# Two-layer transformer trunk with gated FFNs, attention mixers and per-layer embedding gates

A Trainium2 kernel in Tile, and a series of changes to it. Each change is traced through the code, then its result is given.

Two 128-token tiles `h[0]` and `h[1]` stay in SBUF through two layers of FFN, attention mixer, FFN and embedding gate. Each projection splits activations and weights into high and low F32R parts and accumulates three passes per K block in a PSUM bank. The gain-scaled, transposed activation is built once by `Act.fin`, and `inv_rms` supplies the row scale from ScalarE square sums and a short Newton chain. In the mixers the `heads_T` transposes are queued in `pend` and issued by `flush`, so that most of them fall inside later projections, while `attend` scores units four ahead of the value products. Semaphores and slots come from the framework, which follows the reads and writes of each tile in code order; the opening section fixes engine order with `manual_schedule`.

## The inputs

The reference program's inputs, by name, type and shape:

~~~text
x: float32 [1, 256, 1024]
p: float32 [2, 1, 256, 256]
norm_g: float32 [2, 8, 1024]
ffn_wi: float32 [2, 2, 1024, 5632]
ffn_wo: float32 [2, 2, 2816, 1024]
ple_proj: float32 [2, 256, 1024]
ple_gate: float32 [2, 1024, 1024]
a_wqkv: float32 [1, 1024, 4608]
a_wo: float32 [1, 512, 1024]
b_wqkv: float32 [1, 1024, 1536]
b_wo: float32 [1, 1024, 1024]
b_sink: float32 [1, 16]
c_wqkv: float32 [0, 1024, 3072]
c_wo: float32 [0, 1024, 1024]
c_rpb: float32 [0, 16, 15, 31]
~~~

## The kernel

This version passes the check below.

~~~python
from contextlib import ExitStack
import concourse.bass as bass
import concourse.tile as tile
from concourse import mybir
from concourse.masks import make_identity
from concourse._compat import with_exitstack
F32 = mybir.dt.float32
F32R = mybir.dt.float32r
I32 = mybir.dt.int32
AF = mybir.ActivationFunctionType
ALU = mybir.AluOpType
P = 128
D = 1024
KT = D // P
DFF = 2816
NJ = DFF // 256
DH = 64
EPS = 1e-6
LO = 512
WARM = 9
PASSES = ((0, 0), (0, 1), (1, 0))
@with_exitstack
def trunk_kernel(ctx, tc, x, p, norm_g, ffn_wi, ffn_wo, ple_proj, ple_gate, a_wqkv, a_wo,
                 b_wqkv, b_wo, b_sink, rope, mask_a, mask_b, out):
    nc = tc.nc
    pool = lambda name, bufs, **kw: ctx.enter_context(tc.tile_pool(name=name, bufs=bufs, **kw))
    const = pool("const", 1)
    stat = pool("stat", 8)
    raws = pool("raws", 4)
    wts = pool("wts", 9)
    hgs = pool("hgs", 1)
    m4 = pool("m4", 11)
    w2 = pool("w2", 12)
    ps_y = pool("ps_y", 4, space=bass.MemoryType.PSUM)
    ps_a = pool("ps_a", 2, space=bass.MemoryType.PSUM)
    ps_t = pool("ps_t", 2, space=bass.MemoryType.PSUM)
    ident = const.tile([P, P], F32, name="ident")
    make_identity(nc, ident)
    h = [const.tile([P, D], F32, name=f"h{t}") for t in range(2)]
    def small():
        return stat.tile([P, 1], F32, name="small", tag="small", bufs=40)
    def w2_tile(shape, dt=F32):
        return w2.tile(shape, dt, name="w2t", tag="w2t")
    def m4_tile(shape, dt=F32):
        return m4.tile(shape, dt, name="m4t", tag="m4t")
    def bank(which, shape=(P, 512)):
        pl = {"y": ps_y, "a": ps_a, "t": ps_t}[which]
        return pl.tile(list(shape), F32, name=f"ps{which}", tag=f"ps{which}")
    def split(dst_hi, dst_lo, src):
        nc.scalar.copy(dst_hi, src)
        nc.vector.tensor_tensor(dst_lo, src, dst_hi.bitcast(F32), ALU.subtract)
    def weight(loads, later=False):
        raw = raws.tile([P, 1024], F32, name="raw", tag="raw")
        w = wts.tile([P, 2, 1024], F32R, name="w", tag="w")
        for dst, src in loads:
            nc.sync.dma_start(dst(raw), src)
        def halves():
            for i in range(0, 1024, 512):
                split(w[:, 0, i:i + 512], w[:, 1, i:i + 512], raw[:, i:i + 512])
            return w
        if later:
            return halves
        nc.scalar.copy(w[:, 0, :], raw)
        for i in range(0, 1024, LO):
            nc.vector.tensor_tensor(w[:, 1, i:i + LO], raw[:, i:i + LO], w[:, 0, i:i + LO].bitcast(F32), ALU.subtract)
        return w
    def weight_kt2(src, c, cols, later=False):
        n = len(cols)
        wd = 512 // n
        v = src[c * 256:(c + 1) * 256, :].rearrange("(kt p) f -> p kt f", p=P)
        return weight([
            (lambda r, i=i: r.rearrange("p (kt f) -> p kt f", kt=2)[:, :, i * wd:(i + 1) * wd],
             v[:, :, c0:c0 + wd]) for i, c0 in enumerate(cols)], later)
    def weight_rows(src, k):
        return weight([(lambda r: r, src[k * P:(k + 1) * P, :])])
    def inv_rms(parts, factor):
        k = 256.0 / (3.0 * factor)
        accs = []
        for a in parts:
            junk = w2_tile([P, 512])
            s = small()
            nc.scalar.activation(junk, a, AF.Square, scale=k / 32.0, accum_out=s)
            accs.append(s)
        v, z0, t0, z1, t1, q, r = [small() for _ in range(7)]
        ts = nc.gpsimd.tensor_scalar
        ts(v, accs[0], accs[1], EPS * k * k, ALU.add, ALU.add)
        ts(z0.bitcast(I32), v.bitcast(I32), -0.5, 1597463007.0 - 2.0 ** 31, ALU.mult, ALU.add)
        ts(t0, z0, z0, v, ALU.mult, ALU.mult)
        ts(z1, t0, -3.0, z0, ALU.add, ALU.mult)
        ts(t1, z1, z1, v, ALU.mult, ALU.mult)
        ts(q, t1, -40.0 / 3.0, t1, ALU.add, ALU.mult)
        ts(r, q, 80.0, z1, ALU.add, ALU.mult)
        return r
    def load_g(row):
        gb = const.tile([P, D], F32, name="gb", tag="gb", bufs=2)
        nc.sync.dma_start(gb, norm_g[row // 8, row % 8:row % 8 + 1, :].partition_broadcast(P))
        return gb
    class Act:
        def __init__(self, t, row):
            self.t, self.row, self.T, self._rstd = t, row, None, None
        def fin(self):
            if self.T is not None:
                return
            t = self.t
            self.T = hgs.tile([P, 2, D], F32R, name=f"hgT{t}", tag=f"hgT{t}")
            hgs_ = []
            for q in range(2):
                pt = bank("t")
                for k in range(4):
                    kk = 4 * q + k
                    nc.tensor.transpose(pt[:, k * P:(k + 1) * P], h[t][:, kk * P:(kk + 1) * P], ident)
                hg = w2_tile([P, 4, P])
                nc.vector.tensor_tensor(hg, pt.rearrange("p (k q) -> p k q", k=4),
                                        gcol[:, 4 * q:4 * q + 4, self.row].unsqueeze(2).broadcast_to([P, 4, P]), ALU.mult)
                hgs_.append(hg)
            for q, hg in enumerate(hgs_):
                qs = slice(q * 512, (q + 1) * 512)
                split(self.T[:, 0, qs], self.T[:, 1, qs], hg.rearrange("p k q -> p (k q)"))
        @property
        def rstd(self):
            if self._rstd is None:
                hh = h[self.t]
                self._rstd = inv_rms([hh[:, 0:512], hh[:, 512:1024]], 1.0)
            return self._rstd
    def boundary(t, y, gb, factor, row):
        yg = []
        for i in range(2):
            g = w2_tile([P, 512])
            nc.vector.tensor_tensor(g, y[i], gb[:, i * 512:(i + 1) * 512], ALU.mult)
            yg.append(g)
        r = inv_rms(y, factor)
        for i in range(2):
            s = slice(i * 512, (i + 1) * 512)
            nc.vector.scalar_tensor_tensor(h[t][:, s], yg[i], r, h[t][:, s], ALU.mult, ALU.add)
        if row is not None:
            return Act(t, row)
    def lhs(a, hl, k):
        return a.T[:, hl, k * P:(k + 1) * P]
    def nothing():
        pass
    def proj(ps, a, ws, mid=nothing, part=range(4), hi_first=False):
        a.fin()
        if hi_first:
            order = [(kk, 0) for kk in range(8)] + [(kk, n) for kk in range(8) for n in (1, 2)]
            for i, (kk, n) in enumerate(order):
                xh, wh = PASSES[n]
                nc.tensor.matmul(ps, lhs(a, xh, kk), ws[kk // 2][:, wh, (kk % 2) * 512:(kk % 2 + 1) * 512],
                                 start=(i == 0), stop=(i == 23))
            return
        for c in part:
            for k in range(2):
                for n, (xh, wh) in enumerate(PASSES):
                    nc.tensor.matmul(ps, lhs(a, xh, 2 * c + k), ws[c][:, wh, k * 512:(k + 1) * 512],
                                     start=(c == 0 and k == 0 and n == 0), stop=(c == 3 and k == 1 and n == 2))
            if c == 1:
                mid()
    def rowprods(y, lhsf, ws, first=True, last=True, tail=2, after=None):
        n = len(ws)
        tail = min(tail, n) if last else 0
        def one(k, half):
            for i, (xh, wh) in enumerate(PASSES):
                nc.tensor.matmul(y[half], lhsf(k, xh), ws[k][:, wh, half * 512:(half + 1) * 512],
                                 start=(first and k == 0 and i == 0), stop=(last and k == n - 1 and i == 2))
        for k in range(n - tail):
            for half in range(2):
                one(k, half)
            if after:
                after(k)
        for half in range(2):
            for k in range(n - tail, n):
                one(k, half)
    def ffn(acts, wi, wo, g_row, row, nxt, first=None):
        w1, w2s, sus, uT, y, fps = {}, {}, {}, {}, {}, {}
        if first:
            w1[0] = first[0]
        def f1(t, j, mid=nothing, part=range(4)):
            if j not in w1:
                w1[j] = [weight_kt2(wi, c, (j * 256, DFF + j * 256)) for c in range(4)]
            if 0 in part:
                fps[t] = bank("a")
            ps = fps[t]
            proj(ps, acts[t], w1[j], mid, part, first is not None and t == 0 and j == 0)
            if 3 not in part:
                return
            su = w2_tile([P, 2, 256])
            nc.scalar.activation(su[:, 0, :], ps[:, 0:256], AF.Silu, scale=acts[t].rstd)
            nc.vector.scalar_tensor_tensor(su[:, 1, :], ps[:, 256:512], acts[t].rstd, su[:, 0, :],
                                           ALU.mult, ALU.mult)
            sus[t, j] = su
        def tr(t, j):
            su = sus.pop((t, j))
            pt = bank("t")
            for f in range(2):
                nc.tensor.transpose(pt[:, f * P:(f + 1) * P], su[:, 1, f * P:(f + 1) * P], ident)
            u = w2_tile([P, 2, 256], F32R)
            split(u[:, 0, :], u[:, 1, :], pt[:, 0:256])
            uT[t, j] = u
        def f2(t, j):
            if j not in w2s:
                w2s[j] = [weight_rows(wo, 2 * j + f) for f in range(2)]
            if j == 0:
                y[t] = [bank("y") for _ in range(2)]
            u = uT.pop((t, j))
            rowprods(y[t], lambda f, hl: u[:, hl, f * P:(f + 1) * P], w2s[j], j == 0, j == NJ - 1)
        f1(0, 0)
        f1(0, 1, acts[1].fin)
        if first:
            first[1].close()
        tr(0, 0)
        f1(1, 0)
        tr(0, 1)
        f2(0, 0)
        f1(1, 1)
        tr(1, 0)
        f2(1, 0)
        for j in range(2, NJ - 1):
            f1(0, j)
            tr(1, j - 1)
            f1(1, j)
            tr(0, j)
            f2(0, j - 1)
            f2(1, j - 1)
            if j == 2:
                gb = load_g(g_row)
                if first:
                    load_tokens([rp[:, t, :] for t in range(2)], rope)
        j = NJ - 1
        f1(0, j)
        tr(1, j - 1)
        f2(0, j - 1)
        tr(0, j)
        f1(1, j, part=(0, 1))
        f2(0, j)
        a0 = boundary(0, y[0], gb, 0.5, row)
        f1(1, j, part=(2, 3))
        f2(1, j - 1)
        nxt()
        tr(1, j)
        a0.fin()
        f2(1, j)
        a1 = boundary(1, y[1], gb, 0.5, row)
        return [a0, a1]
    rp = const.tile([P, 2, 32], F32, name="rp")
    def rope_(q, t, nh):
        v = q.rearrange("p (h d) -> p h d", d=DH)
        rt = w2_tile([P, 2, 8, 16])
        cc = rp[:, t, 0:16].unsqueeze(1).broadcast_to([P, nh, 16])
        sn = rp[:, t, 16:24].unsqueeze(1).broadcast_to([P, nh, 8])
        sp = rp[:, t, 24:32].unsqueeze(1).broadcast_to([P, nh, 8])
        a, b = rt[:, 0, 0:nh, :], rt[:, 1, 0:nh, :]
        nc.vector.tensor_tensor(b[:, :, 0:8], v[:, :, 8:16], sn, ALU.mult)
        nc.vector.tensor_tensor(b[:, :, 8:16], v[:, :, 0:8], sp, ALU.mult)
        nc.vector.tensor_tensor(a, v[:, :, 0:16], cc, ALU.mult)
        nc.vector.tensor_tensor(v[:, :, 0:16], a, b, ALU.add)
    def neg_scaled(a):
        r = small()
        nc.vector.tensor_scalar(r, a.rstd, -0.125, None, ALU.mult)
        return r
    def heads_T(src, dst, t, n):
        pt = bank("t")
        for i in range(n):
            nc.tensor.transpose(pt[:, i * P:(i + 1) * P], src[:, i * P:(i + 1) * P], ident)
        nc.scalar.copy(dst, pt[:, 0:n * P].rearrange("p (n q) -> p n q", n=n))
    def pv_out(o_ps, oT, slot):
        split(oT[:, 0, slot, :], oT[:, 1, slot, :], o_ps[:, 0:P])
    def transpose_p(sm_of, kts):
        pt = bank("t")
        for i, a in enumerate(kts):
            nc.tensor.transpose(pt[:, i * P:(i + 1) * P], sm_of(a), ident)
        pT = w2_tile([P, 4, P])
        nc.scalar.copy(pT, pt.rearrange("p (n q) -> p n q", n=4))
        return pT
    def out_proj(t, oTs, ws, y):
        rowprods(y, lambda k, hl: oTs[k // 4][:, hl, k % 4, :], ws)
    def mixer_a(acts, gb, row):
        msk = const.tile([P, 2, 512], F32, name="msk", tag="msk")
        nc.sync.dma_start(msk, mask_a.rearrange("(t p) k -> p t k", p=P))
        ns = {}
        def nscale(t):
            if t not in ns:
                ns[t] = neg_scaled(acts[t])
            return ns[t]
        V = {}
        qT, kT = {}, {}
        pend = []
        def flush():
            while pend:
                pend.pop()()
        def block(kind, g):
            ws = [weight_kt2(a_wqkv[0], c, ((kind * 3 + g) * 512,)) for c in range(4)]
            if kind == 2:
                dst = V[g] = m4_tile([P, 2, 512])
            else:
                dst = (qT, kT)[kind][g] = m4_tile([P, 4, 256])
            def one(t, mid=flush):
                ps = bank("a")
                proj(ps, acts[t], ws, mid)
                if kind == 2:
                    nc.scalar.activation(dst[:, t, :], ps, AF.Copy, scale=acts[t].rstd)
                    return
                q = w2_tile([P, 512])
                nc.scalar.activation(q, ps, AF.Copy, scale=nscale(t) if kind == 0 else acts[t].rstd)
                rope_(q, t, 8)
                pend.append(lambda: heads_T(q, dst[:, :, t * P:(t + 1) * P], t, 4))
            return one
        def scores(t, hd):
            rows = slice(64 * (hd % 2), 64 * (hd % 2) + 64)
            pr = hd // 2
            s = bank("y")
            qs = slice(t * P, (t + 1) * P)
            for g, (c0, ks) in enumerate(((0, slice(0, 256)), (256, qs), (384, qs))):
                n = ks.stop - ks.start
                nc.tensor.matmul(s[:, c0:c0 + n], qT[g][rows, pr, qs], kT[g][rows, pr, ks], start=True, stop=True)
            sm = w2_tile([P, 512])
            mn, den, rd = small(), small(), small()
            nc.vector.tensor_tensor_reduce(sm, s, msk[:, t, :], 1.0, 3e38, ALU.add, ALU.min, accum_out=mn)
            nc.scalar.activation(sm, sm, AF.Exp, scale=-1.0, bias=mn, accum_out=den)
            nc.vector.reciprocal(rd, den)
            nc.vector.tensor_scalar(sm, sm, rd, None, ALU.mult)
            return sm
        oT, o_ps = {}, {}
        pTs = {}
        def trans(t, hd):
            sm = sms.pop((t, hd))
            pTs[t, hd] = transpose_p(lambda i: sm[:, i * P:(i + 1) * P], range(4))
        def values(t, hd):
            pT = pTs.pop((t, hd))
            if hd % 2 == 0:
                o_ps[t] = bank("a")
            rows = slice(64 * (hd % 2), 64 * (hd % 2) + 64)
            for i, (g, kt) in enumerate(((0, 0), (0, 1), (1, t), (2, t))):
                nc.tensor.matmul(o_ps[t][rows, 0:P], V[g][:, kt, hd * DH:(hd + 1) * DH], pT[:, i, :],
                                 start=(i == 0), stop=(i == 3))
            if hd == 0:
                oT[t] = m4_tile([P, 2, 4, P], F32R)
            if hd % 2 == 1:
                pv_out(o_ps[t], oT[t], hd // 2)
        b0 = block(2, 0)
        b0(0)
        b1 = block(2, 1)
        b1(0, acts[1].fin)
        b0(1)
        b1(1)
        for g in range(3):
            for kind in range(2):
                b = block(kind, g)
                b(0)
                b(1)
        b = block(2, 2)
        b(0)
        sms = {}
        units = [(t, hd) for t in range(2) for hd in range(8)]
        def score(n):
            if n < len(units):
                sms[units[n]] = scores(*units[n])
        b(1, lambda: [score(n) for n in range(2)])
        return attend(units, score, trans, values, 2,
                      [lambda k=k: weight_rows(a_wo[0], k) for k in range(4)],
                      lambda t: [oT[t]], gb, row)
    def attend(units, score, trans, values, done, wload, oTs, gb, row, flush=nothing):
        ahead = 4
        for n in range(done, ahead):
            score(n)
        trans(*units[0])
        res, ws = [], []
        def finish(t):
            if not ws:
                ws.extend(f() for f in wload)
            y = [bank("y") for _ in range(2)]
            out_proj(t, oTs(t), ws, y)
            res.append(boundary(t, y, gb, 1.0, row))
        for n, u in enumerate(units):
            score(n + ahead)
            if n == 1:
                flush()
            if n + 1 < len(units):
                trans(*units[n + 1])
            values(*u)
            if n == 8:
                finish(0)
        res[0].fin()
        finish(1)
        return res
    def mixer_b(acts, gb, row):
        msk = const.tile([P, 2, 512], F32, name="msk", tag="msk")
        nc.sync.dma_start(msk[:, :, 0:256], mask_b.rearrange("(t p) k -> p t k", p=P))
        nsk = const.tile([P, 16], F32, name="nsk")
        nc.sync.dma_start(nsk, b_sink[0:1, :].partition_broadcast(P))
        nc.vector.tensor_scalar(nsk, nsk, -1.0, None, ALU.mult)
        ns = {}
        def nscale(t):
            if t not in ns:
                ns[t] = neg_scaled(acts[t])
            return ns[t]
        V = m4_tile([P, 2, 256])
        kT = m4_tile([P, 2, 256])
        qT = [m4_tile([P, 4, 256]) for _ in range(2)]
        pend = []
        def flush():
            while pend:
                pend.pop()()
        def kv_block():
            ws = [weight_kt2(b_wqkv[0], c, (1024,)) for c in range(4)]
            def one(t, mid=flush):
                ps = bank("a")
                proj(ps, acts[t], ws, mid)
                k = w2_tile([P, 512])
                nc.scalar.activation(k[:, 0:256], ps[:, 0:256], AF.Copy, scale=acts[t].rstd)
                nc.scalar.activation(V[:, t, :], ps[:, 256:512], AF.Copy, scale=acts[t].rstd)
                rope_(k[:, 0:256], t, 4)
                pend.append(lambda: heads_T(k, kT[:, :, t * P:(t + 1) * P], t, 2))
            return one
        def q_block(a):
            ws = [weight_kt2(b_wqkv[0], c, (a * 512,)) for c in range(4)]
            def one(t, mid=flush):
                ps = bank("a")
                proj(ps, acts[t], ws, mid)
                q = w2_tile([P, 512])
                nc.scalar.activation(q.rearrange("p (i u d) -> p u i d", u=2, d=DH),
                                     ps.rearrange("p (u i d) -> p u i d", u=2, d=DH),
                                     AF.Copy, scale=nscale(t))
                rope_(q, t, 8)
                pend.append(lambda: heads_T(q, qT[a][:, :, t * P:(t + 1) * P], t, 4))
            return one
        def scores(t, un):
            a, ih, u = un // 4, un // 2 % 2, un % 2
            s = bank("y")
            sm = w2_tile([P, 2, 257])
            mn = stat.tile([P, 2], F32, name="pair", tag="pair", bufs=12)
            den = stat.tile([P, 2], F32, name="pair", tag="pair", bufs=12)
            rd = stat.tile([P, 2], F32, name="pair", tag="pair", bufs=12)
            rows = slice(64 * u, 64 * u + 64)
            hd0 = 8 * a + 4 * u + 2 * ih
            for i in range(2):
                nc.tensor.matmul(s[:, i * 256:(i + 1) * 256], qT[a][rows, 2 * ih + i, t * P:(t + 1) * P],
                                 kT[rows, a, :], start=True, stop=True)
            nc.vector.tensor_copy(sm[:, :, 256], nsk[:, hd0:hd0 + 2])
            for i in range(2):
                nc.vector.tensor_tensor_reduce(sm[:, i, 0:256], s[:, i * 256:(i + 1) * 256], msk[:, t, 0:256], 1.0,
                                               nsk[:, hd0 + i:hd0 + i + 1], ALU.add, ALU.min,
                                               accum_out=mn[:, i:i + 1])
                nc.scalar.activation(sm[:, i, :], sm[:, i, :], AF.Exp, scale=-1.0, bias=mn[:, i:i + 1],
                                     accum_out=den[:, i:i + 1])
            nc.vector.reciprocal(rd, den)
            for i in range(2):
                nc.vector.tensor_scalar(sm[:, i, 0:256], sm[:, i, 0:256], rd[:, i:i + 1], None, ALU.mult)
            return sm
        oT, o_ps = {}, {}
        pTs = {}
        def trans(t, un):
            sm = sms.pop((t, un))
            pTs[t, un] = transpose_p(lambda n: sm[:, n // 2, (n % 2) * P:(n % 2 + 1) * P], range(4))
        def values(t, un):
            a, ih, u = un // 4, un // 2 % 2, un % 2
            pT = pTs.pop((t, un))
            if u == 0:
                o_ps[t] = bank("a")
            kv = 2 * a + u
            for i in range(2):
                for kt in range(2):
                    nc.tensor.matmul(o_ps[t][64 * u:64 * u + 64, i * P:(i + 1) * P], V[:, kt, kv * DH:(kv + 1) * DH],
                                     pT[:, 2 * i + kt, :], start=(kt == 0), stop=(kt == 1))
            if un % 4 == 0:
                oT[t, a] = m4_tile([P, 2, 4, P], F32R)
            if u == 1:
                o = oT[t, a]
                split(o[:, 0, 2 * ih:2 * ih + 2, :].rearrange("p n q -> p (n q)"),
                      o[:, 1, 2 * ih:2 * ih + 2, :].rearrange("p n q -> p (n q)"), o_ps[t][:, 0:256])
        def wo_pair(k):
            a, i = divmod(k, 4)
            r0 = (8 * a + i) * DH
            return weight([(lambda r, u=u: r[64 * u:64 * u + 64, :], b_wo[0, r0 + 256 * u:r0 + 256 * u + 64, :])
                           for u in range(2)])
        b0 = kv_block()
        b0(0)
        b1 = q_block(0)
        b1(0, acts[1].fin)
        b0(1)
        b1(1)
        b = q_block(1)
        b(0)
        units = [(t, un) for t in range(2) for un in range(8)]
        sms = {}
        def score(n):
            if n < len(units):
                sms[units[n]] = scores(*units[n])
        def mid():
            flush()
            for n in range(2):
                score(n)
        b(1, mid)
        return attend(units, score, trans, values, 2, [lambda k=k: wo_pair(k) for k in range(8)],
                      lambda t: [oT[t, 0], oT[t, 1]], gb, row, flush)
    def emb_load(layer):
        pin = w2_tile([P, 2, 256])
        load_tokens([pin[:, t, :] for t in range(2)], p[layer, 0])
        def prep():
            pt = bank("t")
            for k in range(2):
                for t in range(2):
                    c0 = k * 256 + t * P
                    nc.tensor.transpose(pt[:, c0:c0 + P], pin[:, t, k * P:(k + 1) * P], ident)
            pT = m4_tile([P, 2, 512], F32R)
            split(pT[:, 0, :], pT[:, 1, :], pt)
            return pT
        return prep
    def emb(layer, pT):
        ws = [weight_rows(ple_proj[layer], k) for k in range(2)]
        e = []
        for t in range(2):
            et = m4_tile([P, D])
            for i in range(2):
                ps = bank("a")
                for k in range(2):
                    for n, (xh, wh) in enumerate(PASSES):
                        nc.tensor.matmul(ps, pT[:, xh, k * 256 + t * P:k * 256 + (t + 1) * P],
                                         ws[k][:, wh, i * 512:(i + 1) * 512],
                                         start=(k == 0 and n == 0), stop=(k == 1 and n == 2))
                nc.scalar.activation(et[:, i * 512:(i + 1) * 512], ps, AF.Copy, scale=0.5)
            e.append(et)
        return e
    def ple(acts, e, layer, gb, row):
        ws, res = [], []
        for t in range(2):
            acts[t].fin()
            if not ws:
                ws = [weight_rows(ple_gate[layer], k) for k in range(8)]
            z = [bank("y") for _ in range(2)]
            if t == 0:
                rowprods(z, lambda k, hl: lhs(acts[0], hl, k), ws,
                         after=lambda k: acts[1].fin() if k == 5 else None)
            else:
                rowprods(z, lambda k, hl: lhs(acts[1], hl, k), ws, tail=2 if row is not None else 8,
                         after=lambda k: res[0].fin() if k == 5 and row is not None else None)
            r = small()
            nc.vector.tensor_scalar(r, acts[t].rstd, 0.5, None, ALU.mult)
            vs = []
            for i in range(2):
                s = slice(i * 512, (i + 1) * 512)
                th = w2_tile([P, 512])
                nc.scalar.activation(th, z[i], AF.Tanh, scale=r)
                nc.vector.scalar_tensor_tensor(e[t][:, s], th, 1.0, e[t][:, s], ALU.add, ALU.mult)
                vs.append(e[t][:, s])
            res.append(boundary(t, vs, gb, 1.0, row))
            if row is None:
                store_tokens(t)
        return res
    def load_tokens(dsts, src):
        v = src.rearrange("(m r) d -> r m d", r=4)
        for t in range(2):
            for s in range(2):
                nc.sync.dma_start(dsts[t][64 * s:64 * s + 64, :], v[2 * t + s])
    def store_tokens(t):
        v = out[0].rearrange("(m r) d -> r m d", r=4)
        for i in range(2):
            for s in range(2):
                c = slice(i * 512, (i + 1) * 512)
                nc.sync.dma_start(v[2 * t + s][:, c], h[t][64 * s:64 * s + 64, c])
    v = x[0].rearrange("(m r) d -> r m d", r=4)
    gall = m4_tile([16, D])
    nc.sync.dma_start(gall, norm_g.rearrange("l n d -> (l n) d"))
    for i in range(2):
        for r in range(2):
            nc.sync.dma_start(h[0][64 * r:64 * r + 64, i * 512:(i + 1) * 512], v[r][:, i * 512:(i + 1) * 512])
    first = [weight_kt2(ffn_wi[0, 0], c, (0, DFF), later=True) for c in range(4)]
    for r in range(2):
        nc.sync.dma_start(h[1][64 * r:64 * r + 64, :], v[2 + r])
    gcol = const.tile([P, KT, 16], F32, name="gcol")
    acts = [Act(t, 0) for t in range(2)]
    E = mybir.EngineType
    start = ExitStack()
    start.enter_context(tc.manual_schedule(engines={E.PE}))
    with tc.manual_schedule(engines={E.DVE, E.Activation}):
        warm = small()
        nc.vector.memset(warm, 0.0)
        nc.scalar.activation(warm, warm, AF.Silu)
        pw = bank("a")
        for i in range(WARM):
            nc.tensor.matmul(pw[:, 0:P], ident, ident, start=True, stop=True)
        pt = bank("t")
        for k in range(KT):
            nc.tensor.transpose(pt[:, 16 * k:16 * k + 16], gall[:, k * P:(k + 1) * P], ident[0:16, 0:16])
        nc.vector.tensor_copy(gcol.rearrange("p k n -> p (k n)"), pt[:, 0:16 * KT])
        acts[0].fin()
        first = [f() for f in first]
        acts[0].rstd
    for layer in range(2):
        b = 8 * layer
        acts = ffn(acts, ffn_wi[layer, 0], ffn_wo[layer, 0], b + 1, b + 2, nothing, None if layer else (first, start))
        acts = (mixer_a if layer == 0 else mixer_b)(acts, load_g(b + 3), b + 4)
        box = []
        prep = emb_load(layer)
        acts = ffn(acts, ffn_wi[layer, 1], ffn_wo[layer, 1], b + 5, b + 6,
                   lambda: box.append(emb(layer, prep())))
        acts = ple(acts, box[0], layer, load_g(b + 7), b + 8 if layer == 0 else None)
_INS = ['x', 'p', 'norm_g', 'ffn_wi', 'ffn_wo', 'ple_proj', 'ple_gate', 'a_wqkv', 'a_wo', 'b_wqkv', 'b_wo', 'b_sink']
_OUT = (1, 256, 1024)
def _tables():
    import numpy as np
    n = 256
    pos = np.arange(n, dtype=np.float32)
    inv = np.float32(500000.0) ** (-np.arange(0, 16, 2, dtype=np.float32) / np.float32(16))
    ang = pos[:, None] * inv[None, :].astype(np.float32)
    c, s = np.cos(ang).astype(np.float32), np.sin(ang).astype(np.float32)
    rope = np.concatenate([c, c, -s, s], axis=1)
    order = np.concatenate([np.arange(r, n, 4) for r in range(4)])
    rel = order[None, :] - order[:, None]
    big = np.float32(1e30)
    zero = np.float32(0.0)
    own = np.stack([np.arange(128) + 128 * (i // 128) for i in range(n)])
    orel = np.take_along_axis(rel, own, axis=1)
    ma = np.concatenate([
        np.where(np.abs(rel) <= 64, zero, big),
        np.where((orel % 4 == 0) & (np.abs(orel) <= 256), zero, big),
        np.where((orel % 16 == 0) & (np.abs(orel) <= 1024), zero, big)], axis=1).astype(np.float32)
    mb = np.where(np.abs(rel) <= 128, zero, big).astype(np.float32)
    return {"rope": rope, "mask_a": ma, "mask_b": mb}
def kernel(**inputs):
    import numpy as _np
    import concourse.bacc as _bacc
    import concourse.tile as _tile
    from concourse.bass_utils import run_bass_kernel_spmd as _run
    nc = _bacc.Bacc("TRN2", target_bir_lowering=False, num_devices=1)
    arrays, args = {}, []
    for name, a in [(n, inputs[n]) for n in _INS] + list(_tables().items()):
        a = _np.ascontiguousarray(a)
        arrays[f"in_{name}_dram"] = a
        args.append(nc.dram_tensor(f"in_{name}_dram", a.shape, mybir.dt.from_np(a.dtype), kind="ExternalInput").ap())
    args.append(nc.dram_tensor("out_dram", _OUT, F32, kind="ExternalOutput").ap())
    with _tile.TileContext(nc) as tc:
        trunk_kernel(tc, *args)
    r = _run(nc, [arrays], core_ids=[0])
    return r.results[0]["out_dram"]
~~~

## The check

Each version is built for the chip and then run in the instruction-level simulator with its race detector on. The run must end, and the outputs must be finite and agree with the reference within bounds. A version can fail by a data race (a PSUM bank conflict among them), a semaphore race, a deadlock, NaN or inf, wrong values, a read of memory that it has not written, or a refusal by the build. The simulator fills memory that was never written with NaN and refuses most reads of bytes that still belong to an earlier tile. Tile gives a tile its slot at its first write; tiles of one tag take their slots in the order in which the code first writes them, while other ready work may be reordered; a deadlock over slots is found when the kernel is built.

## Change 1, to the kernel above

~~~diff
--- before.py
+++ after.py
@@ -103,7 +103,6 @@
                 return
             t = self.t
             self.T = hgs.tile([P, 2, D], F32R, name=f"hgT{t}", tag=f"hgT{t}")
-            hgs_ = []
             for q in range(2):
                 pt = bank("t")
                 for k in range(4):
@@ -112,16 +111,9 @@
                 hg = w2_tile([P, 4, P])
                 nc.vector.tensor_tensor(hg, pt.rearrange("p (k q) -> p k q", k=4),
                                         gcol[:, 4 * q:4 * q + 4, self.row].unsqueeze(2).broadcast_to([P, 4, P]), ALU.mult)
-                hgs_.append(hg)
-            for q, hg in enumerate(hgs_):
                 qs = slice(q * 512, (q + 1) * 512)
                 split(self.T[:, 0, qs], self.T[:, 1, qs], hg.rearrange("p k q -> p (k q)"))
-        @property
-        def rstd(self):
-            if self._rstd is None:
-                hh = h[self.t]
-                self._rstd = inv_rms([hh[:, 0:512], hh[:, 512:1024]], 1.0)
-            return self._rstd
+            self.rstd = inv_rms([h[t][:, 0:512], h[t][:, 512:1024]], 1.0)
     def boundary(t, y, gb, factor, row):
         yg = []
         for i in range(2):
~~~

`Act.fin` now splits each `hg` right after producing it and computes `self.rstd` eagerly, replacing the lazy `rstd` property. Two things are to be checked: whether every read of `rstd` comes after `fin` on the same `Act`, with `h[t]` unchanged from when the property read it, and whether the new first-write order of `w2t` and `small` tiles can always obtain slots, including under `manual_schedule`.

`f1` and the mixer blocks read `rstd` after `proj`, which opens with `a.fin()`; `nscale(t)` is evaluated after that same `proj`; `ple` calls `acts[t].fin()` at the top of its loop; the bare `acts[0].rstd` follows `acts[0].fin()`. `h[t]` is written only by the opening loads and by `boundary`, which creates the next `Act` after both its writes. Each `fin` and all its consumers therefore lie between the same two writes of `h[t]`.

One `fin` first-writes four `w2t` tiles: two `hg`, each read only by its own `split`, and two `junk`, which nothing reads. Around the call `f1(0, 1, acts[1].fin)` only `su` and `pin` are held, and at every other call that builds `T` at most one `k` or `u`; 12 slots cover that. Of nine `small` tiles only the result lives on, against 40 slots. In the manual block, DVE copies `gcol` before either `hg` product, which frees the `pst` bank for the `q = 1` transposes. Each `split` then waits on earlier transposes and copies, and the two squares need only the loaded `h[0]`. No wait points forward.

Verdict: it passes the check.

Result: the version passed the check.

## Change 2, to the kernel above

~~~diff
--- before.py
+++ after.py
@@ -82,14 +82,14 @@
             nc.scalar.activation(junk, a, AF.Square, scale=k / 32.0, accum_out=s)
             accs.append(s)
         v, z0, t0, z1, t1, q, r = [small() for _ in range(7)]
-        ts = nc.gpsimd.tensor_scalar
-        ts(v, accs[0], accs[1], EPS * k * k, ALU.add, ALU.add)
-        ts(z0.bitcast(I32), v.bitcast(I32), -0.5, 1597463007.0 - 2.0 ** 31, ALU.mult, ALU.add)
-        ts(t0, z0, z0, v, ALU.mult, ALU.mult)
-        ts(z1, t0, -3.0, z0, ALU.add, ALU.mult)
-        ts(t1, z1, z1, v, ALU.mult, ALU.mult)
-        ts(q, t1, -40.0 / 3.0, t1, ALU.add, ALU.mult)
-        ts(r, q, 80.0, z1, ALU.add, ALU.mult)
+        stt = nc.vector.scalar_tensor_tensor
+        nc.vector.tensor_scalar(v, accs[0], accs[1], EPS * k * k, ALU.add, ALU.add)
+        nc.vector.tensor_scalar(z0.bitcast(I32), v.bitcast(I32), -0.5, 1597463007.0 - 2.0 ** 31, ALU.mult, ALU.add)
+        stt(t0, z0, z0, v, ALU.mult, ALU.mult)
+        stt(z1, t0, -3.0, z0, ALU.add, ALU.mult)
+        stt(t1, z1, z1, v, ALU.mult, ALU.mult)
+        stt(q, t1, -40.0 / 3.0, t1, ALU.add, ALU.mult)
+        stt(r, q, 80.0, z1, ALU.add, ALU.mult)
         return r
     def load_g(row):
         gb = const.tile([P, D], F32, name="gb", tag="gb", bufs=2)
@@ -484,11 +484,7 @@
         def score(n):
             if n < len(units):
                 sms[units[n]] = scores(*units[n])
-        def mid():
-            flush()
-            for n in range(2):
-                score(n)
-        b(1, mid)
+        b(1, lambda: [score(n) for n in range(2)])
         return attend(units, score, trans, values, 2, [lambda k=k: wo_pair(k) for k in range(8)],
                       lambda t: [oT[t, 0], oT[t, 1]], gb, row, flush)
     def emb_load(layer):
~~~

The arithmetic of `inv_rms` moves from GpSimd to the Vector engine, using `scalar_tensor_tensor` for the Newton steps, and the last `q_block` callback in `mixer_b` scores two units without calling `flush()`. Two things are to be checked: whether the `I32` seed and Newton steps keep their values on the Vector engine, and whether `heads_T` fills each part of `qT[1]` before `scores` reads it.

`scalar_tensor_tensor` takes input, scalar, second input, as `boundary` shows with `yg[i], r, h[t][:, s]`. So `stt(t0, z0, z0, v, ...)` is `(z0 * z0) * v`, and `stt(z1, t0, -3.0, z0, ...)` is `(t0 - 3) * z0`. The Trainium skill's page "VectorE: DVE Perf Modes" gives fp32 arithmetic for integer operands; near 2^30 that rounds the seed by about 128 units, which is about 1.5e-5 of a mantissa. This place holds.

In `mixer_b`, `b(0)` of `q_block(1)` queues the `heads_T` for columns 0 to 127 of `qT[1]`. The lambda given to `b(1, ...)` runs `score(0)` and `score(1)`, both with `a = 0`, and drains nothing, so two entries enter `attend`. There `flush()` stands under `n == 1`, after that trip's `score(n + ahead)`. At `n == 0`, `score(4)` takes unit `(0, 4)`: `a = 1`, and its matmul reads `qT[1][rows, 0, 0:128]`. `qT[1]` has had no first write, so no write orders this read, and it meets `m4t` bytes that still belong to an earlier tile.

Verdict: it reads memory that it has not written, or goes out of bounds.

Result: the version read memory that it had not written, or went out of bounds.

~~~text
RuntimeError: Attempt to read data for sbuf tensor m4t_6732 (id: 1053) accessed memory that's potentially conflicting with
  - m4t_2490 (line 45, id: 367)
~~~

## Change 3, to the kernel above

~~~diff
--- before.py
+++ after.py
@@ -371,8 +371,6 @@
             res.append(boundary(t, y, gb, 1.0, row))
         for n, u in enumerate(units):
             score(n + ahead)
-            if n == 1:
-                flush()
             if n + 1 < len(units):
                 trans(*units[n + 1])
             values(*u)
@@ -484,13 +482,10 @@
         def score(n):
             if n < len(units):
                 sms[units[n]] = scores(*units[n])
-        def mid():
-            flush()
-            for n in range(2):
-                score(n)
-        b(1, mid)
+        b(1, lambda: [score(n) for n in range(2)])
+        flush()
         return attend(units, score, trans, values, 2, [lambda k=k: wo_pair(k) for k in range(8)],
-                      lambda t: [oT[t, 0], oT[t, 1]], gb, row, flush)
+                      lambda t: [oT[t, 0], oT[t, 1]], gb, row)
     def emb_load(layer):
         pin = w2_tile([P, 2, 256])
         load_tokens([pin[:, t, :] for t in range(2)], p[layer, 0])
~~~

In `mixer_b` the last `q_block` callback only scores two units, and one `flush()` before `attend` replaces the flushes in `mid` and at `n == 1`. Two things are to be checked: whether each `scores` call reads only parts of `qT` and `kT` that an earlier `heads_T` has written, and whether the `w2t` slots suffice while both pending `q` tiles are held alongside the first two `sm` tiles.

Before `b(1, ...)`, the flushes inside `b0(1)`, `b1(1)` and `b(0)` have issued both halves of `kT` and both halves of `qT[0]`. The lambda scores units `(0, 0)` and `(0, 1)`, where `a = un // 4 = 0`, so only `qT[0]` and `kT` are read. After `b(1, ...)`, `pend` holds the two `heads_T` of `qT[1]`; the new `flush()` pops both, columns 128 to 255 and then 0 to 127. The first unit with `a = 1` is `score(4)`, called at `n = 0` inside `attend`, which starts after that line. `mixer_a` has an empty `pend` by then, because `b(0)` of `block(2, 2)` drains it and value blocks queue nothing.

The `w2t` tiles held together are the first `q`, two `sm`, the second `q` and its `rt`: five of 12 slots. `flush()` reads both `q` tiles through transposes into the two `pst` banks, each emptied by its own ScalarE copy. None of these needs a later `w2t` tile, so the slots of both `q` tiles return without waiting on anything in `attend`.

Verdict: it passes the check.

Result: the version passed the check.

## Change 4, to the kernel above

~~~diff
--- before.py
+++ after.py
@@ -82,14 +82,14 @@
             nc.scalar.activation(junk, a, AF.Square, scale=k / 32.0, accum_out=s)
             accs.append(s)
         v, z0, t0, z1, t1, q, r = [small() for _ in range(7)]
-        ts = nc.gpsimd.tensor_scalar
-        ts(v, accs[0], accs[1], EPS * k * k, ALU.add, ALU.add)
-        ts(z0.bitcast(I32), v.bitcast(I32), -0.5, 1597463007.0 - 2.0 ** 31, ALU.mult, ALU.add)
-        ts(t0, z0, z0, v, ALU.mult, ALU.mult)
-        ts(z1, t0, -3.0, z0, ALU.add, ALU.mult)
-        ts(t1, z1, z1, v, ALU.mult, ALU.mult)
-        ts(q, t1, -40.0 / 3.0, t1, ALU.add, ALU.mult)
-        ts(r, q, 80.0, z1, ALU.add, ALU.mult)
+        stt = nc.vector.scalar_tensor_tensor
+        nc.vector.tensor_scalar(v, accs[0], accs[1], EPS * k * k, ALU.add, ALU.add)
+        nc.vector.tensor_scalar(z0.bitcast(I32), v.bitcast(I32), -0.5, 1597463007.0 - 2.0 ** 31, ALU.mult, ALU.add)
+        stt(t0, z0, z0, v, ALU.mult, ALU.mult)
+        stt(z1, t0, -3.0, z0, ALU.add, ALU.mult)
+        stt(t1, z1, z1, v, ALU.mult, ALU.mult)
+        stt(q, t1, -40.0 / 3.0, t1, ALU.add, ALU.mult)
+        stt(r, q, 80.0, z1, ALU.add, ALU.mult)
         return r
     def load_g(row):
         gb = const.tile([P, D], F32, name="gb", tag="gb", bufs=2)
~~~

The whole scalar chain of `inv_rms` moves from GpSimd to the Vector engine, with `scalar_tensor_tensor` replacing `tensor_scalar` in the five Newton steps. Two things are to be checked: whether the operand order of `scalar_tensor_tensor` and the `I32` seed give the same `r` on the Vector engine, and whether the chain's place in DVE order under `manual_schedule` leaves every wait satisfiable.

In `boundary`, `scalar_tensor_tensor` computes `(yg * r) + h`, so its order is input, scalar, second input. The five `stt` lines then give `z0²v`, `(t0 - 3)z0`, `z1²v`, `(t1 - 40/3)t1` and `(q + 80)z1`. With `z0` near `-1/√v` these run about 1, `2/√v`, 4, -37.3 and `85.3/√v`, which is `factor` over the rms because `k = 256 / (3 * factor)`. The Trainium skill's page "VectorE: DVE Perf Modes" states fp32 arithmetic for integer operands; rounding the seed by 128 units near 2^30 is far below the seed's own error. All operands start at partition 0.

`acts[0].rstd` is the last statement of the manual block. DVE thus runs the `hg` products, the `split` subtractions and eight weight subtractions, then the seven-step chain. The chain waits on two ScalarE squares, which follow ScalarE's `split` copies and need only `h[0]`. No ScalarE line in the block reads the chain. In `f1` the `Silu` takes the property's result as its scale, so the squares precede it on ScalarE. Every wait points backwards.

Verdict: it passes the check.

Result: the version passed the check.

## Change 5, to the kernel above

~~~diff
--- before.py
+++ after.py
@@ -508,15 +508,11 @@
         ws = [weight_rows(ple_proj[layer], k) for k in range(2)]
         e = []
         for t in range(2):
+            ps = [bank("a") for _ in range(2)]
+            rowprods(ps, lambda k, hl: pT[:, hl, k * 256 + t * P:k * 256 + (t + 1) * P], ws)
             et = m4_tile([P, D])
             for i in range(2):
-                ps = bank("a")
-                for k in range(2):
-                    for n, (xh, wh) in enumerate(PASSES):
-                        nc.tensor.matmul(ps, pT[:, xh, k * 256 + t * P:k * 256 + (t + 1) * P],
-                                         ws[k][:, wh, i * 512:(i + 1) * 512],
-                                         start=(k == 0 and n == 0), stop=(k == 1 and n == 2))
-                nc.scalar.activation(et[:, i * 512:(i + 1) * 512], ps, AF.Copy, scale=0.5)
+                nc.scalar.activation(et[:, i * 512:(i + 1) * 512], ps[i], AF.Copy, scale=0.5)
             e.append(et)
         return e
     def ple(acts, e, layer, gb, row):
@@ -552,16 +548,13 @@
                 nc.sync.dma_start(dsts[t][64 * s:64 * s + 64, :], v[2 * t + s])
     def store_tokens(t):
         v = out[0].rearrange("(m r) d -> r m d", r=4)
-        for i in range(2):
-            for s in range(2):
-                c = slice(i * 512, (i + 1) * 512)
-                nc.sync.dma_start(v[2 * t + s][:, c], h[t][64 * s:64 * s + 64, c])
+        for s in range(2):
+            nc.sync.dma_start(v[2 * t + s], h[t][64 * s:64 * s + 64, :])
     v = x[0].rearrange("(m r) d -> r m d", r=4)
+    for r in range(2):
+        nc.sync.dma_start(h[0][64 * r:64 * r + 64, :], v[r])
     gall = m4_tile([16, D])
     nc.sync.dma_start(gall, norm_g.rearrange("l n d -> (l n) d"))
-    for i in range(2):
-        for r in range(2):
-            nc.sync.dma_start(h[0][64 * r:64 * r + 64, i * 512:(i + 1) * 512], v[r][:, i * 512:(i + 1) * 512])
     first = [weight_kt2(ffn_wi[0, 0], c, (0, DFF), later=True) for c in range(4)]
     for r in range(2):
         nc.sync.dma_start(h[1][64 * r:64 * r + 64, :], v[2 + r])
~~~

`emb` now computes both halves through `rowprods` into two `psa` banks at once, and the `h[0]` loads and output stores become whole-row DMAs, with the `h[0]` loads issued before `gall`. Two things are to be checked: whether both `psa` slots become free for `emb` where `nxt()` is called, and whether `rowprods` with two entries in `ws` starts and stops each bank's accumulation exactly once.

In the last trips of `ffn`, `f1(0, j)` and `f1(1, j, part=(2, 3))` each end with a `Silu` and a `scalar_tensor_tensor` reading their `psa` bank. Both stand before `nxt()`, and nothing later reads those two banks, so both slots return. For `t = 0`, `emb` fills two banks and ScalarE copies each into `et`; those copies need only the matmuls and an `m4t` slot, with `pT` and two `et` tiles the `m4t` tiles of this step. They free both banks for `t = 1`.

With two entries in `ws`, `tail = min(2, 2)` and `range(n - tail)` is empty. The closing loops run `half` outside and `k` inside, giving six matmuls per bank: `start` holds only at `k = 0, i = 0`, and `stop` only at `k = 1, i = 2`. The lambda is used inside its own trip, so `t` is right.

Two 64-by-1024 DMAs cover the same rows of `h[0]` as four 64-by-512 ones. Each store reads both halves of `h[t]`, so it depends on both writes in `boundary`.

Verdict: it passes the check.

Result: the version passed the check.
